# A change to a kernel

A Trainium2 kernel in raw Bass. Each change is traced through the code before it is run; then its result is given, and at the end why.

## The inputs

From the reference program:

~~~python
D_MODEL = 1024
BATCH = 1
SEQ = 512
DEPTH = 2
GRID_W = 64
N_MIXERS = 2
NA_HEADS = 16
NA_HEAD_DIM = D_MODEL // NA_HEADS
NA_KH = 8
NA_KW = 16
DA_HEADS = 8
DA_HEAD_DIM = D_MODEL // (2 * DA_HEADS)
Q_BLOCK = 128
T5_BUCKETS = 32
T5_MAX_DIST = 128
D_FF = 2816
CONV_WIDTH = 3
PLE_DIM = 256
N_NORMS = 5
N_A_LAYERS = (DEPTH + 1) // 2
N_B_LAYERS = DEPTH // 2
EPS = 1e-6
DEPTH_2 = 1
CHUNK = 64
HEAD_DIM = 64
N_MIX_HEADS = D_MODEL // HEAD_DIM
MLA_HEADS = N_MIX_HEADS // 4
RWKV_HEADS = (N_MIX_HEADS - MLA_HEADS) // 2
GDN_HEADS = N_MIX_HEADS - MLA_HEADS - RWKV_HEADS
RWKV_WIDTH = RWKV_HEADS * HEAD_DIM
MLA_WIDTH = MLA_HEADS * HEAD_DIM
GDN_WIDTH = GDN_HEADS * HEAD_DIM
MIX_WIDTH = RWKV_WIDTH + MLA_WIDTH + GDN_WIDTH
RWKV_DECAY_LORA = 64
RWKV_ICLR_LORA = 64
RWKV_GATE_LORA = 128
RWKV_GN_EPS = 64e-5
MLA_NOPE_DIM = 64
MLA_ROPE_DIM = 32
MLA_QK_DIM = MLA_NOPE_DIM + MLA_ROPE_DIM
MLA_V_DIM = HEAD_DIM
MLA_Q_LORA = 256
MLA_KV_LORA = 128
ROPE_BASE = 10000.0
def setup_inputs(seed=0):
    out = dict(first_inputs(seed))
    for name, value in second_inputs(seed + 1).items():
        if name != "x":
            out[name + "_2"] = value
    return out
def setup_inputs(seed=0):
    import zlib
    import numpy as np
    out = dict(_drawn_inputs(seed))
    spreads = {}
    factors = {'t5_table': 3.665,
     'ffn_conv_b': 3.503,
     'rwkv_w2_2': 8.0,
     'rwkv_a0_2': 8.0,
     'rwkv_k_k_2': 2.976,
     'rwkv_k_a_2': 2.774,
     'rwkv_gn_g_2': 8.0,
     'rwkv_gn_b_2': 53.357,
     'mla_q_norm_g_2': 8.0,
     'mla_w_uq_2': 2.777,
     'mla_kv_norm_g_2': 8.0,
     'mla_q_qk_g_2': 8.0,
     'mla_k_qk_g_2': 8.0,
     'gdn_o_norm_g_2': 7.171,
     'ln_ffn_g_2': 4.636,
     'rwkv_r_k_2': 2.807}
    for name, (base, spread) in spreads.items():
        noise = np.random.default_rng([zlib.crc32(name.encode()), seed]).standard_normal(out[name].shape)
        drawn = base * np.exp(spread * noise) if base else spread * noise
        out[name] = jnp.asarray(drawn.astype(out[name].dtype))
    for name, factor in factors.items():
        out[name] = (out[name] * factor).astype(out[name].dtype)
    return out
~~~

## The kernel

This version passes the check below. Parts that the changes do not touch are left out, as marked.

~~~python
import math
from collections import namedtuple
from contextlib import ExitStack
import numpy as np
import concourse.bass as bass
from concourse import mybir
F32 = mybir.dt.float32
F32R = mybir.dt.float32r
I32 = mybir.dt.int32
ALU = mybir.AluOpType
ACT = mybir.ActivationFunctionType
AX = mybir.AxisListType
LN_EXP = "natural_log_exp_and_others"
P = 128
S = 512
TT = S // P
D = 1024
DT = D // P
GRID_W, GRID_H = 64, 8
NA_HEADS, NA_KH, NA_KW = 16, 8, 16
QC = 16
NB = GRID_W // QC
# ... lines 23 to 29 left out
FT = FF // P
PLE_T = 2
FF2_T = 32
# ... lines 33 to 40 left out
BLK = 8
RING = 4
SLOTS = 4
FIRST = 3
# ... lines 45 to 48 left out
PARAMS = {}
# ... lines 50 to 57 left out
        PARAMS[name] = at
# ... lines 59 to 129 left out
class Program:
    def __init__(self, nc, ctx, dram):
        self.nc, self.dram = nc, dram
        self.sb = lambda name, shape, dt=F32: ctx.enter_context(nc.sbuf_tensor(name, shape, dt))
        with ExitStack() as under:
            self.qk_hi = under.enter_context(nc.sbuf_tensor("qk_hi", [P, 4, S], F32R))
        self.X = self.sb("X", [P, DT, S])
        self.H = self.sb("H", [P, DT, S])
        self.rstd = self.sb("rstd", [P, S])
        self.ring = self.sb("ring", [P, RING, BLK * P])
        self.par = self.sb("par", [P, N_PARAMS])
        self.const = self.sb("const", [P, N_CONSTS])
        self.ring_full = [ctx.enter_context(nc.semaphore(f"ring_full{i}")) for i in range(RING)]
        self.chunk_split = ctx.enter_context(nc.semaphore("chunk_split"))
# ... lines 144 to 146 left out
        self.chunk_done = ctx.enter_context(nc.semaphore("chunk_done"))
        self.g = 0
    def c(self, name, rows=slice(0, P)):
        at, n = CONSTS[name]
        return self.const[rows, at:at + n]
    def p(self, name, j=0, rows=slice(0, P)):
        return self.par[rows, PARAMS[name] + j:PARAMS[name] + j + 1]
    def refill(self, sp, n, after=0):
        w = self.dram["weights"]
        g0 = self.g + after
# ... lines 157 to 167 left out
class Stage:
    def __init__(self, prog, name):
        self.k, self.name, self.sems = prog, name, {}
    def __enter__(self):
        self.ctx = ExitStack()
# ... lines 173 to 181 left out
    def sem(self, name):
        self.sems[name] = self.k.nc.alloc_semaphore(f"{self.name}_{name}")
        return self.sems[name]
    def sb(self, name, shape, dt=F32):
        return self.ctx.enter_context(self.k.nc.sbuf_tensor(f"{self.name}_{name}", shape, dt))
# ... lines 187 to 195 stand in the diff
            self.w_hi = st.sb("w_hi", [P, slots, BLK * P], F32R)
            self.w_lo = st.sb("w_lo", [P, slots, BLK * P], F32R)
            self.r_hi = st.sb("r_hi", [P, rhs_slots or rhs_tiles, S], F32R)
# ... lines 199 to 205 stand in the diff
        return self.r_lo[:, n, :] if n < self.rhs_slots else self.more[n - self.rhs_slots][1]
    def round_chunk(self, act, turn, c):
        k, g = self.k, self.g0 + c
        act.wait_ge(k.ring_full[g % RING], turn * 16 + 16 * (g // RING + 1))
        if c >= self.slots:
            act.wait_ge(k.chunk_done, turn * RING + (g - self.slots + 1))
        act.activation(self.w_hi[:, c % self.slots, :], k.ring[:, g % RING, :], ACT.Copy).then_inc(self.w_rounded, 1)
    def split_chunk(self, dve, turn, c):
        k, g = self.k, self.g0 + c
        dve.wait_ge(self.w_rounded, turn * RING + (c + 1 - self.done_ahead))
        dve.tensor_tensor(self.w_lo[:, c % self.slots, :], k.ring[:, g % RING, :], self.w_hi[:, c % self.slots, :].bitcast(F32),
                          ALU.subtract).then_inc(k.chunk_split, 1)
    def round_rhs(self, act, src, slot):
        act.activation(self.hi(slot), src, ACT.Copy).then_inc(self.rhs_rounded, 1)
    def split_rhs(self, dve, src, slot, ready):
        dve.wait_ge(self.rhs_rounded, ready)
        dve.tensor_tensor(self.lo(slot), src, self.hi(slot).bitcast(F32),
                          ALU.subtract).then_inc(self.rhs_split, 1)
    def multiply(self, pe, psum, c, block, rhs_slot, start, stop):
        cols = slice(block * P, block * P + P)
        hi, lo = self.w_hi[:, c % self.slots, cols], self.w_lo[:, c % self.slots, cols]
        pe.matmul(psum, hi, self.hi(rhs_slot), start=start, stop=False)
        pe.matmul(psum, hi, self.lo(rhs_slot), start=False, stop=False)
        return pe.matmul(psum, lo, self.hi(rhs_slot), start=False, stop=stop)
def linker(eng, sem):
    count = [0]
    def link(ins):
        ins.then_inc(sem, 1)
        count[0] += 1
        eng.wait_ge(sem, count[0])
    return link
def load_weights(k, sp, g):
    sp.dma_start(k.ring[:, g, :], k.dram["weights"][g, :, :]).then_inc(k.ring_full[g], 16)
def load_start(k, sp):
    load_weights(k, sp, 0)
    for j in range(DT):
# ... lines 242 to 306 stand in the diff
        with eng.Fori(0, full // step) as turn:
# ... lines 308 to 333 stand in the diff
        if c >= ahead:
            split(0, c + SLOTS)
    with eng.Fori(0, n // RING - 2) as turn:
        for c in range(RING, 2 * RING):
            step(turn, c)
# ... lines 339 to 344 left out
def down_steps(eng, n, rhs, split, more=0, between=None):
    loops = n // RING - 2
# ... lines 347 to 355 left out
    for c in range((loops + 1) * RING, n):
        if c + 2 < n:
            rhs(0, c + 2)
        if c + SLOTS < n + more:
            split(0, c + SLOTS)
# ... lines 361 to 532 stand in the diff
    def evacuation(st, bank, tile_done, bank_free):
        gate, conv, gelu, value = (k.H[:, 2 * n:2 * n + 2, :] for n in range(4))
        step, gelu_done, mid_done = (st.sem(f"ffn{layer}_{n}") for n in ("step", "gelu_done", "mid_done"))
        def begin(dve):
            dve.sem_inc(mid_done, 2)
            dve.sem_inc(step, 1)
        def vector(dve, turn, j):
# ... lines 540 to 543 left out
            if j % 2:
                dve.tensor_tensor(value[:, b, :], bank(j), k.rstd[:, :], ALU.mult).then_inc(bank_free, 1)
# ... lines 546 to 567 left out
        def mid_ready(act, turn, c):
            act.wait_ge(mid_done, turn * 4 + (c + 3))
# ... lines 570 to 577 left out
def neighborhood(k, st, sp_, banks, sb, rhs, out):
    KEYS = GRID_H * KC
    PAIRS = NA_HEADS // 2
# ... lines 581 to 584 left out
    bias = sb("bias", [P, 4, NB, KEYS])
# ... lines 586 to 589 left out
    acc = banks[:, 0:3, :]
# ... lines 591 to 599 left out
    g0 = k.g
# ... lines 601 to 680 left out
        for _ in range(5):
# ... lines 682 to 707 left out
        last = PAIRS - 1
# ... lines 709 to 714 left out
        chunk((2, last), middle=lambda: scores(last, 1))
# ... lines 716 to 733 left out
        def split(c):
            sp_.split_chunk(dve, 0, c)
# ... lines 736 to 815 left out
        last = PAIRS - 1
# ... lines 817 to 882 left out
        last = PAIRS - 1
# ... lines 884 to 911 left out
    sq, ms = k.H[:, 4:6, :], k.H[:, 6:8, :]
# ... lines 913 to 916 left out
    acc = banks[:, 0:3, :]
# ... lines 918 to 921 left out
     halved, mixed, turned, t_free, weighed, o_out, squared, summed, ms_out, rs_done, normed, out_rounded, out_split, x_kept, qk_rounded, qk_split) = (st.sem(f"da_{n}") for n in (
         "x_squared", "gathered", "x_summed", "lned", "rstd_done", "evacuated", "lam_loaded", "prep", "lam_exped", "scored", "added",
         "maxed", "exped", "inverted", "halved", "mixed", "turned", "t_free", "weighed", "o_out", "squared", "summed", "ms_out",
         "rs_done", "normed", "out_rounded", "out_split", "x_kept", "qk_rounded", "qk_split"))
    rel_loaded = [st.sem(f"da_rel_loaded{n}") for n in range(2)]
    g0 = k.g + at
    def bank(c):
        return o_ps if c == FIRST else acc[:, c % 3, :]
# ... lines 930 to 933 left out
        first = blocks_before(n - 1) // DT if n else 0
# ... lines 935 to 1065 left out
        def split(c):
            sp_.split_chunk(dve, 0, at + c)
# ... lines 1068 to 1232 left out
    def round_x(act, j):
        act.activation(sp_.hi(rhs[j]), k.X[:, j, :], ACT.Copy, scale=k.p("g10", j)).then_inc(sp_.rhs_rounded, 1)
    def square_x(act, j):
        act.activation(k.H[:, j, :], k.X[:, j, :], ACT.Square).then_inc(x_squared, 1)
    def lo_x(dve, j):
        dve.wait_ge(sp_.rhs_rounded, rhs_at + j + 1)
        dve.scalar_tensor_tensor(out=sp_.lo(rhs[j]), in0=k.X[:, j, :], scalar=k.p("g10", j), in1=sp_.hi(rhs[j]).bitcast(F32),
                                 op0=ALU.mult, op1=ALU.subtract).then_inc(sp_.rhs_split, 1)
    def gather_x(dve, j):
        dve.wait_ge(x_squared, 2 * j + 2)
        dve.tensor_tensor(k.H[:, 2 * j, :], k.H[:, 2 * j, :], k.H[:, 2 * j + 1, :], ALU.add).then_inc(gathered, 1)
# ... lines 1244 to 1246 left out
AHEAD = 2
IN_SLOTS = 3
# ... lines 1249 to 1257 left out
    mid = sb("mid", [P, FT, S])
    proj_a = sb("proj_a", [P, 4, S])
    proj_b = mid[:, 4:8, :]
    pre, gate, prod = mid[:, 8:10, :], mid[:, 10:12, :], mid[:, 12:14, :]
# ... lines 1262 to 1265 left out
    g0 = k.g
    down_bank = [4, 5, 6, 7, 0, 1, 2, 3]
# ... lines 1268 to 1274 left out
    def out(o):
        return banks[:, down_bank[o], :]
    def chunk_done(eng, c):
        eng.wait_ge(k.chunk_done, g0 + c + 1)
    def up_done(eng, turn, j):
        eng.wait_ge(k.chunk_done, turn * 4 + (g0 + UP + j + 1))
    def out_done(eng, o):
        if o < DT - 1:
            eng.wait_ge(s["tile_done"], o + 1)
        else:
            chunk_done(eng, PB - 1)
# ... lines 1286 to 1292 left out
    ev = ffn_in_out(k, layer, mid)(st, up_bank, up_done, s["bank_free"])
    def sync(sp, pt_free=None, buffers_free=None):
        if pt_free:
            pt_free(sp)
        sp.dma_start(pt[:, :, :], k.dram["pT"][layer].rearrange("(t p) s -> p t s", p=P)).then_inc(s["pt_loaded"], 16)
        att.sync(sp, buffers_free) if buffers_free else att.sync(sp)
        k.refill(sp, GATE + DT - WO + (AHEAD + 1 if layer else 0), WO)
# ... lines 1300 to 1331 left out
        def up(turn, j, free=True, between=None):
# ... lines 1333 to 1340 left out
        def down(turn, c, start=False, stop=False):
# ... lines 1342 to 1348 left out
                    mm.then_inc(s["tile_done"], 1)
# ... lines 1350 to 1367 left out
        up(0, 3, free=False, between=lambda: mean_square(7, 1))
        up(0, 4, free=False)
        up(0, 5, free=False)
# ... lines 1371 to 1377 left out
        loops = (FT - 1) // RING - 1
# ... lines 1379 to 1523 left out
                    dve.tensor_tensor(k.X[:, j, :], k.X[:, j, :], m[:, j, :], ALU.add).then_inc(s["added"], 1)
# ... lines 1525 to 1529 left out
                dve.tensor_tensor(k.H[:, 0, :], k.H[:, 0, :], k.H[:, j, :], ALU.add).then_inc(s["gathered"], 1)
# ... lines 1531 to 1540 left out
        dve.sem_inc(s["bank_free"], 4)
# ... lines 1542 to 1596 left out
    def gpsimd(pool):
        ev.gpsimd(pool)
# ... lines 1599 to 1606 left out
        sp_ = Splitter(k, st, DT, DT + 2)
# ... lines 1608 to 1632 left out
            def _(sp):
                tail0.sync(sp)
                tail1.sync(sp, tail0.pt_free, tail0.buffers_free)
            @block.tensor
            def _(pe):
                tail0.tensor(pe)
                tail1.tensor(pe)
            @block.vector
            def _(dve):
                tail0.vector(dve)
                tail1.vector(dve)
            @block.scalar
            def _(act):
                tail0.scalar(act)
                tail1.scalar(act)
            @block.gpsimd
            def _(pool):
                tail0.gpsimd(pool)
                tail1.gpsimd(pool)
# ... lines 1652 to 1657 left out
class Ahead:
    def __init__(self, k, st, sp_, banks):
        self.k, self.sp_, self.banks = k, sp_, banks
        self.squared, self.gathered, self.summed, self.lned, self.rstd_done = (
            st.sem(f"ahead_{n}") for n in ("squared", "gathered", "summed", "lned", "rstd_done"))
        self.ctx = ExitStack()
    def place(self):
        k = self.k
        with ExitStack() as ctx:
            def sb(name, shape, dt=F32R):
                return ctx.enter_context(k.nc.sbuf_tensor(f"ahead_{name}", shape, dt))
            sb("under", [P, HYBRID_WORDS - LAYER_WORDS], F32)
            self.r_hi = sb("r_hi", [P, DT, S])
            self.w_hi, self.w_lo = (sb(name, [P, IN_SLOTS, BLK * P]) for name in ("w_hi", "w_lo"))
            self.r_lo = sb("r_lo", [P, DT, S])
# ... lines 1673 to 1675 left out
    def round_x(self, act, j):
        act.activation(self.r_hi[:, j, :], self.k.X[:, j, :], ACT.Copy, scale=self.k.p("ln_mix", j)).then_inc(self.sp_.rhs_rounded, 1)
    def square_x(self, act, j):
        act.activation(self.k.H[:, j, :], self.k.X[:, j, :], ACT.Square).then_inc(self.squared, 1)
    def lo_x(self, dve, j):
        dve.wait_ge(self.sp_.rhs_rounded, 2 * LAYER_RHS + j + 1)
        dve.scalar_tensor_tensor(out=self.r_lo[:, j, :], in0=self.k.X[:, j, :], scalar=self.k.p("ln_mix", j),
                                 in1=self.r_hi[:, j, :].bitcast(F32), op0=ALU.mult, op1=ALU.subtract).then_inc(self.sp_.rhs_split, 1)
    def gather_x(self, dve, j):
        dve.wait_ge(self.squared, j + 1)
        if j > 1:
            dve.wait_ge(self.gathered, j - 1)
        dve.tensor_tensor(self.k.H[:, 0, :], self.k.H[:, 0, :], self.k.H[:, j, :], ALU.add).then_inc(self.gathered, 1)
    def tensor(self, pe, pre_done):
        k, sp_ = self.k, self.sp_
# ... lines 1691 to 1702 left out
    def scalar(self, act, gate_added):
# ... lines 1704 to 1708 left out
        act.wait_ge(self.summed, 1)
        act.activation(k.rstd[:, :], self.banks[:, 6, :], ACT.Ln, scale=1.0 / D, bias=k.eps[:, 0:1]).then_inc(self.lned, 1)
        act.wait_ge(self.lned, 1)
        act.activation(k.rstd[:, :], k.rstd[:, :], ACT.Exp, scale=-0.5).then_inc(self.rstd_done, 1)
    def vector(self, dve):
        k, c = self.k, 2 * LAYER_CHUNKS + AHEAD
        dve.wait_ge(self.sp_.w_rounded, c + 1)
        dve.tensor_tensor(self.w_lo[:, AHEAD % IN_SLOTS, :], k.ring[:, c % RING, :], self.w_hi[:, AHEAD % IN_SLOTS, :].bitcast(F32),
                          ALU.subtract).then_inc(k.chunk_split, 1)
# ... lines 1718 to 1720 left out
def mixer_inputs(k, ahead, pi, kr, bi, ki, pc, rows2, cols):
    order = in2_order()
# ... lines 1723 to 1729 stand in the diff
        omm = st.sb("omm", [P, 11])
        omka = st.sb("omka", [P, MIX_T])
# ... lines 1732 to 1744 left out
        g0 = k.g
# ... lines 1746 to 1751 left out
        with k.nc.Block() as block:
            @block.sync
            def _(sp):
                k.refill(sp, IN_T - AHEAD - 1, AHEAD + 1)
            @block.tensor
            def _(pe):
# ... lines 1758 to 1927 left out
                        dve.sem_inc(s["bank_free"], 1)
                    else:
                        dve.tensor_tensor(pi[:, order[c], :], acc[:, c % 4, :], k.rstd[:, :], ALU.mult).then_inc(s["bank_free"], 1)
# ... lines 1931 to 2019 left out
def chunk_operators(k, pi, bi, kr, ki, mt, n0, pc, el, rows, cols):
# ... lines 2021 to 2023 left out
    PAIRS = 2 * MIX_T
# ... lines 2025 to 2038 left out
        ps = st.ps("ps", [P, 8, S])
# ... lines 2040 to 2050 left out
        def bank(i, n):
            if i == 0 and n < 6:
                n = (n + 4) % 6
            return SETUP[((0, 9, 20, 31, 42, 51)[i] + n) % 3]
# ... lines 2055 to 2609 left out
        self.ms = ms
# ... lines 2611 to 2616 left out
    def c(self, name, rows=slice(0, P)):
        at, n = MLA_CONSTS[name]
        return self.mc[rows, at:at + n]
def recurrence(k, mt, n0, qt, y0, pi, la):
# ... lines 2621 to 2623 left out
    with Stage(k, "rec") as st:
# ... lines 2625 to 2627 left out
        ready, stepped, y_done, added = (st.sem(n) for n in ("ready", "stepped", "y_done", "added"))
        loaded, weights_loaded, squared, scaled, silued, gq_done, trig, chain, sin_done, summed = (st.sem(n) for n in (
            "loaded", "weights_loaded", "squared", "scaled", "silued", "gq_done", "trig", "chain", "sin_done", "summed"))
        with k.nc.Block() as block:
# ... lines 2632 to 2693 left out
            def _(dve):
# ... lines 2695 to 2717 left out
                dve.tensor_scalar(la.gq, k.par[:, at:at + 2], MLA_QK ** -0.5, None, ALU.mult).then_inc(gq_done, 1)
# ... lines 2719 to 2725 left out
                dve.wait_ge(added, 2 * NCH)
# ... lines 2727 to 2729 left out
C3 = TWO_PI - C1 - C2
ROUND = 1.5 * 2 ** 23
# ... lines 2732 to 2738 stand in the diff
        ms = la.ms
        vt = st.sb("vt", [P, TT, 256])
        t2 = st.sb("t2", [P, 2, S])
        nmax, tot, inv = (st.sb(n, [P, 2, 2]) for n in ("nmax", "tot", "inv"))
        names = ("mean_done", "squared", "var_done", "ln_done", "rs_done", "o_mid", "o_done", "out_done", "a_ps", "a_out", "qk_sq", "v_ps", "v_out",
                 "cos_done", "sin_times", "roped", "normed", "scored", "masked", "maxed", "exped", "inverted", "w_done", "turned", "et_out",
                 "weighed", "tile_a", "tile_b", "added", "lat_ln", "lat_rs")
        s = {n: st.sem(n) for n in names}
# ... lines 2747 to 2755 left out
        misc = pi[r32, MISC, :]
        s_ps, t_ps, o_ps = a[:, 0:2, :], a[:, 2:4, :], ms[:, 1:3, :]
# ... lines 2758 to 2763 stand in the diff
            return a[:, 1 + w % 3, :]
# ... lines 2765 to 2771 stand in the diff
                    pe.wait_ge(s["squared"], w + 1)
                    if w >= 3:
                        pe.wait_ge(s["ln_done"], w - 2)
                    pe.matmul(sc(w), k.c("heads"), sq[order[w]], start=True, stop=True).then_inc(s["var_done"], 1)
                def up(u):
# ... lines 2777 to 2839 left out
                        mm.then_inc(s["tile_b"], 1)
# ... lines 2841 to 2918 left out
                out_b(5, 3)
                for m in range(7):
# ... lines 2921 to 2926 stand in the diff
                    act.wait_ge(s["var_done"], w + 1)
                    if w < 6:
                        n = order[w]
                        eps = 1 if n < MIX_T else 0
                        act.activation(sq[n], sc(w), ACT.Ln, scale=1.0 / 64, bias=k.eps[:, eps:eps + 1]).then_inc(s["ln_done"], 1)
# ... lines 2932 to 2937 left out
                    act.activation(nrs[at], sc(w), ACT.Ln, scale=1.0 / MLA_QK, bias=k.eps[:, 0:1]).then_inc(s["ln_done"], 1)
# ... lines 2939 to 2942 left out
                def head_square(n):
                    src = (q + key[0:2] + [misc])[n]
                    dst = nsq[n] if n < 5 else nsq[5][r32, :]
# ... lines 2946 to 3028 left out
                for n in range(2 * TT):
# ... lines 3030 to 3032 left out
                    if n in (1, 2, 3):
                        sp_.round_chunk(act, 0, n + 2)
                    elif n in (5, 6):
# ... lines 3036 to 3043 stand in the diff
                def evacuate(u):
                    dve.wait_ge(s["a_ps"], u + 1)
                    dst = (q + key)[u - 3]
                    dve.tensor_tensor(dst, va(u), la.rs_q if u < 6 else la.rs_kv, ALU.mult).then_inc(s["a_out"], 1)
# ... lines 3048 to 3059 left out
                    dve.tensor_tensor(sq[n], y[n], gate, ALU.mult).then_inc(s["out_done"], 1)
# ... lines 3061 to 3092 left out
                    dve.tensor_tensor(k.X[:, m, :], k.X[:, m, :], acc[m % 2], ALU.add).then_inc(s["added"], 1)
# ... lines 3094 to 3136 left out
                for n in range(2 * TT):
# ... lines 3138 to 3143 left out
                    if n in (1, 2, 3):
                        sp_.split_chunk(dve, 0, n + 2)
                    elif n in (5, 6):
                        sp_.split_chunk(dve, 0, n + 1)
# ... lines 3148 to 3182 stand in the diff
        pi = sb("pi", [P, IN_T, S])
        bi = sb("bi", [P, MIX_T, S])
        kr = sb("kr", [P, MIX_T, TT, 2, P])
# ... lines 3186 to 3188 left out
        with ExitStack() as ctx2:
            def sb2(name, shape):
                return ctx2.enter_context(k.nc.sbuf_tensor(name, shape, F32))
# ... lines 3192 to 3194 left out
            mixer_inputs(k, ahead, pi, kr, bi, ki, pc, rows2, cols)
            ahead.ctx.close()
            mt, n0 = sb2("mt", [P, 2 * MIX_T, NCH, CHUNK]), sb2("n0", [P, 2 * MIX_T, NCH, CHUNK])
            rows = [pi[:, R_WA, :], pi[:, R_G, :], rows2]
# ... lines 3199 to 3208 stand in the diff
        k.eps = k.sb("eps", [P, 4])
        with Stage(k, "eps") as st:
            with nc.Block() as block:
                @block.vector
                def _(dve):
                    for j, v in enumerate((EPS, GN_EPS, -math.pi / 2, 0.0)):
                        dve.memset(k.eps[:, j:j + 1], v)
        with ExitStack() as both:
            banks = both.enter_context(nc.psum_tensor("l_banks", [P, 8, S], F32))
            ahead = layers(k, banks)
# ... lines 3219 to 3279 left out
    first = np.clip(query - NA_KW // 2, 0, GRID_W - NA_KW)
# ... lines 3281 to 3307 left out
    dram = {n: nc.dram_tensor(n, a.shape, mybir.dt.from_np(a.dtype), kind="ExternalInput").ap()
            for n, a in arrays.items()}
    dram["outT"] = nc.dram_tensor("outT", (D, S), F32, kind="ExternalOutput").ap()
# ... lines 3311 to 3313 left out
~~~

## The check

Each version is built for the chip and then run in the instruction-level simulator with its race detector on. The run must end, and the outputs must be finite and agree with the reference within bounds. A version can fail by a data race, a semaphore race, a deadlock, NaN or inf, wrong values, a read of memory that it has not written, or a refusal by the build. The simulator fills memory that was never written with NaN and refuses most reads of bytes that still belong to an earlier tile. The race detector takes semaphore waits and drains, with what follows from them, as order. Queue order serves between TensorE's matmuls and transposes, except in the row-tile case below; on another engine it does not order a compute instruction's write after an earlier compute instruction's read, whatever the distance. It also counts as data races, when nothing orders them, two engines on one PSUM bank and 32-partition quadrant, reads included; two matmuls from different row tiles of one tiling mode into one bank and quadrant; and two Pool instructions in which different Q7 cores both read or both write the same 16 partitions, the cores being counted from each operand's start partition. A wait on an engine's compute instruction covers its earlier compute instructions. Most reads of SBUF or PSUM bytes last written under another tensor's name are refused, padding included.

## Change 1, to the kernel above

~~~diff
--- before.py
+++ after.py
@@ -187,9 +187,9 @@
     def ps(self, name, shape):
         return self.ctx.enter_context(self.k.nc.psum_tensor(f"{self.name}_{name}", shape, F32))
 class Splitter:
-    def __init__(self, k, st, rhs_tiles, rhs_slots=None, slots=SLOTS, ahead=None):
+    def __init__(self, k, st, rhs_tiles, rhs_slots=None, slots=SLOTS, ahead=None, done_ahead=0, prefix=""):
         self.k, self.g0, self.rhs_slots, self.slots = k, k.g, rhs_slots or rhs_tiles, slots
-        self.done_ahead = AHEAD + 1 if ahead else 0
+        self.done_ahead = done_ahead
         if ahead:
             self.w_hi, self.w_lo, self.r_hi, self.r_lo = ahead.w_hi, ahead.w_lo, ahead.r_hi, ahead.r_lo
         else:
@@ -199,7 +199,7 @@
             self.r_lo = st.sb("r_lo", [P, rhs_slots or rhs_tiles, S], F32R)
         self.more = []
         self.w_rounded, self.rhs_rounded, self.rhs_split = (
-            st.sem(n) for n in ("w_rounded", "rhs_rounded", "rhs_split"))
+            st.sem(prefix + n) for n in ("w_rounded", "rhs_rounded", "rhs_split"))
     def hi(self, n):
         return self.r_hi[:, n, :] if n < self.rhs_slots else self.more[n - self.rhs_slots][0]
     def lo(self, n):
@@ -242,65 +242,6 @@
         sp.dma_start(k.X[:, j, :], k.dram["xT"][j * P:j * P + P, :]).then_inc(k.x_loaded[j], 16)
     for g in range(1, RING):
         load_weights(k, sp, g)
-def keep_busy(pe, k, bank, n):
-    for _ in range(n):
-        pe.matmul(bank, k.c("ones"), k.const[:, 0:S], start=True, stop=True)
-class Front:
-    def __init__(self, k, st, splitter, rhs=None, pre=None, ms=None):
-        self.k, self.s, self.rhs, self.pre = k, splitter, rhs, pre
-        if pre:
-            self.ms = ms if ms is not None else st.ps("ms", [P, 2, S])
-            self.squared, self.gathered, self.summed, self.lned, self.rstd_done = (
-                st.sem(n) for n in ("squared", "gathered", "summed", "lned", "rstd_done"))
-    def scalar(self, act):
-        k, s = self.k, self.s
-        s.round_chunk(act, 0, 0)
-        for j in range(DT):
-            if self.pre:
-                act.activation(s.r_hi[:, j, :], k.X[:, j, :], ACT.Copy, scale=k.p(self.pre, j)).then_inc(s.rhs_rounded, 1)
-            else:
-                s.round_rhs(act, self.rhs[:, j, :], j)
-        for c in range(1, s.slots):
-            s.round_chunk(act, 0, c)
-        if self.pre:
-            for j in range(DT):
-                act.activation(k.H[:, j, :], k.X[:, j, :], ACT.Square).then_inc(self.squared, 1)
-    def scalar_rstd(self, act):
-        k = self.k
-        if self.pre:
-            act.preload_act_table_set(LN_EXP)
-            act.wait_ge(self.summed, 1)
-            act.activation(k.rstd[:, :], self.ms[:, 1, :], ACT.Ln, scale=1.0 / D, bias=k.eps[:, 0:1]).then_inc(self.lned, 1)
-            act.wait_ge(self.lned, 1)
-            act.activation(k.rstd[:, :], k.rstd[:, :], ACT.Exp, scale=-0.5).then_inc(self.rstd_done, 1)
-    def vector(self, dve):
-        k, s = self.k, self.s
-        s.split_chunk(dve, 0, 0)
-        for j in range(DT):
-            if self.pre:
-                dve.wait_ge(s.rhs_rounded, j + 1)
-                dve.scalar_tensor_tensor(out=s.r_lo[:, j, :], in0=k.X[:, j, :], scalar=k.p(self.pre, j),
-                                         in1=s.r_hi[:, j, :].bitcast(F32), op0=ALU.mult,
-                                         op1=ALU.subtract).then_inc(s.rhs_split, 1)
-            else:
-                s.split_rhs(dve, self.rhs[:, j, :], j, j + 1)
-        s.split_chunk(dve, 0, 1)
-        s.split_chunk(dve, 0, 2)
-        if self.pre:
-            for j in range(1, DT):
-                dve.wait_ge(self.squared, j + 1)
-                if j > 1:
-                    dve.wait_ge(self.gathered, j - 1)
-                dve.tensor_tensor(k.H[:, 0, :], k.H[:, 0, :], k.H[:, j, :], ALU.add).then_inc(self.gathered, 1)
-        if s.slots > 3:
-            s.split_chunk(dve, 0, 3)
-    def vector_rstd(self, dve):
-        if self.pre:
-            dve.wait_ge(self.rstd_done, 1)
-    def tensor_after(self, pe):
-        if self.pre:
-            pe.wait_ge(self.gathered, DT - 1)
-            pe.matmul(self.ms[:, 1, :], self.k.c("ones"), self.k.H[:, 0, :], start=True, stop=True).then_inc(self.summed, 1)
 def turns(eng, n, step=4):
     full = n // step * step
     if full:
@@ -308,26 +249,6 @@
             yield turn * step, step
     if n > full:
         yield full, n - full
-def slots_ahead(eng, n, split, step=None, first=None):
-    loops = max((n - SLOTS) // RING - 1, 0)
-    if first:
-        first(eng)
-    for c in range(min(RING, n)):
-        if step:
-            step(0, c)
-        if c + SLOTS < n:
-            split(0, c + SLOTS)
-    if loops:
-        with eng.Fori(0, loops) as turn:
-            for c in range(RING, 2 * RING):
-                if step:
-                    step(turn, c)
-                split(turn, c + SLOTS)
-    for c in range((loops + 1) * RING, n):
-        if step:
-            step(0, c)
-        if c + SLOTS < n:
-            split(0, c + SLOTS)
 def up_steps(eng, n, split, step, rhs, ahead=0):
     for c in range(RING):
         step(0, c)
@@ -361,172 +282,6 @@
 class Evacuation:
     def __init__(self, vector=None, scalar=None, gpsimd=None, begin=None, mid_ready=None):
         self.vector, self.scalar, self.gpsimd, self.begin, self.mid_ready = vector, scalar, gpsimd, begin, mid_ready
-def project(k, name, n_tiles, rhs, evacuation, pre=None):
-    with Stage(k, name) as st:
-        sp_ = Splitter(k, st, DT)
-        front = Front(k, st, sp_, rhs, pre)
-        acc = st.ps("acc", [P, 4, S])
-        bank_free = st.sem("bank_free")
-        g0 = k.g
-        def tile_done(eng, turn, j):
-            eng.wait_ge(k.chunk_done, turn * 4 + (g0 + j + 1))
-        ev = evacuation(st, lambda j: acc[:, j % 4, :], tile_done, bank_free)
-        with k.nc.Block() as block:
-            @block.sync
-            def _(sp):
-                k.refill(sp, n_tiles)
-            @block.tensor
-            def _(pe):
-                def tile(turn, j, first=False, between=None):
-                    pe.wait_ge(bank_free, turn * 4 + (j + 1))
-                    pe.wait_ge(k.chunk_split, turn * 4 + (g0 + j + 1))
-                    for b in range(DT):
-                        if first:
-                            pe.wait_ge(sp_.rhs_split, b + 1)
-                        mm = sp_.multiply(pe, acc[:, j % 4, :], j, b, b, b == 0, b == DT - 1)
-                        if between and b == DT // 2:
-                            between(pe)
-                    mm.then_inc(k.chunk_done, 1)
-                if g0:
-                    keep_busy(pe, k, acc[:, 3, :], 4)
-                for j in range(4):
-                    tile(0, j, first=j == 0)
-                    if j == 1:
-                        front.tensor_after(pe)
-                with pe.Fori(0, n_tiles // 4 - 1) as turn:
-                    for j in range(4):
-                        tile(turn, j + 4)
-                for j in range(n_tiles // 4 * 4, n_tiles):
-                    tile(0, j)
-            @block.vector
-            def _(dve):
-                if ev.begin:
-                    ev.begin(dve)
-                dve.sem_inc(bank_free, 4)
-                front.vector(dve)
-                slots_ahead(dve, n_tiles, lambda turn, c: sp_.split_chunk(dve, turn, c),
-                          ev.vector and (lambda turn, j: ev.vector(dve, turn, j)), front.vector_rstd)
-            @block.scalar
-            def _(act):
-                if not pre:
-                    act.preload_act_table_set(LN_EXP)
-                front.scalar(act)
-                slots_ahead(act, n_tiles, lambda turn, c: sp_.round_chunk(act, turn, c),
-                          ev.scalar and (lambda turn, j: ev.scalar(act, turn, j)), front.scalar_rstd)
-            if ev.gpsimd:
-                @block.gpsimd
-                def _(pool):
-                    ev.gpsimd(pool)
-        k.g += n_tiles
-def up_down(k, name, n_up, n_down, evacuation, mid, pre):
-    with Stage(k, name) as st:
-        sp_ = Splitter(k, st, DT, DT + 2)
-        banks = st.ps("banks", [P, 8, S])
-        front = Front(k, st, sp_, None, pre, banks[:, 6:8, :])
-        bank_free, tile_done, added, stored = (st.sem(n) for n in ("bank_free", "tile_done", "added", "stored"))
-        g0, g1 = k.g, k.g + n_up
-        down_bank = [4, 5, 6, 7, 0, 1, 2, 3]
-        def bank(j):
-            return banks[:, j % 4, :]
-        def out(o):
-            return banks[:, down_bank[o], :]
-        def up_done(eng, turn, j):
-            eng.wait_ge(k.chunk_done, turn * 4 + (g0 + j + 1))
-        def out_done(eng, o):
-            if o < DT - 1:
-                eng.wait_ge(tile_done, o + 1)
-            else:
-                eng.wait_ge(k.chunk_done, g1 + n_down)
-        ev = evacuation(st, bank, up_done, bank_free)
-        with k.nc.Block() as block:
-            @block.sync
-            def _(sp):
-                k.refill(sp, n_up + n_down)
-                for o in range(DT):
-                    sp.wait_ge(added, o + 1)
-                    sp.dma_start(k.dram["outT"][o * P:o * P + P, :], k.X[:, o, :]).then_inc(stored, 16)
-                sp.wait_ge(stored, 16 * DT)
-            @block.tensor
-            def _(pe):
-                def up(turn, j, first=False):
-                    pe.wait_ge(bank_free, turn * 4 + (j + 1))
-                    pe.wait_ge(k.chunk_split, turn * 4 + (g0 + j + 1))
-                    for b in range(DT):
-                        if first:
-                            pe.wait_ge(sp_.rhs_split, b + 1)
-                        mm = sp_.multiply(pe, bank(j), j, b, b, b == 0, b == DT - 1)
-                    mm.then_inc(k.chunk_done, 1)
-                def down(turn, c, start=False, stop=False):
-                    pe.wait_ge(sp_.rhs_split, turn * RING + (DT + c + 1))
-                    pe.wait_ge(k.chunk_split, turn * RING + (g1 + c + 1))
-                    for o in range(DT):
-                        if start and o >= 4:
-                            pe.wait_ge(bank_free, n_up + o - 3)
-                        mm = sp_.multiply(pe, out(o), n_up + c, o, DT + c % 2, start, stop)
-                        if stop and o < DT - 1:
-                            mm.then_inc(tile_done, 1)
-                    mm.then_inc(k.chunk_done, 1)
-                keep_busy(pe, k, banks[:, 3, :], 4)
-                for j in range(8):
-                    up(0, j, first=j == 0)
-                    if j == 1:
-                        front.tensor_after(pe)
-                with pe.Fori(0, n_up // 4 - 2) as turn:
-                    for j in range(8, 12):
-                        up(turn, j)
-                for c in range(RING):
-                    down(0, c, start=c == 0)
-                loops = (n_down - 1) // RING - 1
-                with pe.Fori(0, loops) as turn:
-                    for c in range(RING, 2 * RING):
-                        down(turn, c)
-                for c in range((loops + 1) * RING, n_down):
-                    down(0, c, stop=c == n_down - 1)
-            @block.vector
-            def _(dve):
-                if ev.begin:
-                    ev.begin(dve)
-                dve.sem_inc(bank_free, 4)
-                front.vector(dve)
-                front.vector_rstd(dve)
-                def rhs(turn, c):
-                    sp_.split_rhs(dve, mid[:, turn * RING + c, :], DT + c % 2, turn * RING + (DT + c + 1))
-                up_steps(dve, n_up, lambda turn, c: sp_.split_chunk(dve, turn, c), lambda turn, j: ev.vector(dve, turn, j),
-                         rhs)
-                down_steps(dve, n_down, rhs, lambda turn, c: sp_.split_chunk(dve, turn, n_up + c))
-                for o in range(DT):
-                    out_done(dve, o)
-                    dve.tensor_tensor(k.X[:, o, :], k.X[:, o, :], out(o), ALU.add).then_inc(added, 1)
-            @block.scalar
-            def _(act):
-                front.scalar(act)
-                front.scalar_rstd(act)
-                def rhs(turn, c):
-                    if c >= 2:
-                        act.wait_ge(k.chunk_done, turn * RING + (g1 + c - 1))
-                    ev.mid_ready(act, turn, c)
-                    sp_.round_rhs(act, mid[:, turn * RING + c, :], DT + c % 2)
-                up_steps(act, n_up, lambda turn, c: sp_.round_chunk(act, turn, c), lambda turn, j: ev.scalar(act, turn, j),
-                         rhs)
-                down_steps(act, n_down, rhs, lambda turn, c: sp_.round_chunk(act, turn, n_up + c))
-        k.g += n_up + n_down
-def scaled_out(k, dst, scales=None):
-    def evacuation(st, bank, tile_done, bank_free):
-        def vector(dve, turn, j):
-            tile_done(dve, turn, j)
-            scale = 1.0 if scales is None else k.par[:, bass.ds(turn * 4 + (j + PARAMS[scales]), 1)]
-            dve.scalar_tensor_tensor(out=dst[:, turn * 4 + j, :], in0=bank(j), scalar=scale,
-                                     in1=k.rstd[:, :], op0=ALU.mult, op1=ALU.mult).then_inc(bank_free, 1)
-        return Evacuation(vector)
-    return evacuation
-def added_out(k):
-    def evacuation(st, bank, tile_done, bank_free):
-        def vector(dve, turn, j):
-            tile_done(dve, turn, j)
-            dve.tensor_tensor(k.X[:, turn * 4 + j, :], k.X[:, turn * 4 + j, :], bank(j),
-                              ALU.add).then_inc(bank_free, 1)
-        return Evacuation(vector)
-    return evacuation
 def ffn_in_out(k, layer, mid):
     cw = [PARAMS[f"cw{layer}{j}"] for j in range(3)]
     cb = PARAMS[f"cb{layer}"]
@@ -1723,7 +1478,7 @@
     shifted = [c for c in range(IN_T) if order[c] not in (MISC, G_GATE, G_GATE + 1, G_GATE + 2, M_Q, M_Q + 1, M_KV)]
     with Stage(k, "in2") as st:
         st.sb("ahead", [P, AHEAD_WORDS])
-        sp_ = Splitter(k, st, DT, slots=IN_SLOTS, ahead=ahead)
+        sp_ = Splitter(k, st, DT, slots=IN_SLOTS, ahead=ahead, done_ahead=AHEAD + 1)
         acc, side = ahead.banks[:, 0:4, :], ahead.banks[:, 4:8, :]
         bank_a, bank_b, bank_c, bank_d = (side[:, n, :] for n in range(4))
         raw1 = st.sb("raw1", [P, S])
@@ -2732,7 +2487,142 @@
 PI_BELOW = float(np.nextafter(np.float32(math.pi), np.float32(0)))
 OUT_SLOTS = 3
 OUT_A = [5, 6, 7, 0, 1, 2]
-def mixer_tail(k, pi, y, la):
+def relu_squared(k, mid):
+    def evacuation(st, bank, tile_done, bank_free):
+        relu = k.H[:, 0:4, :]
+        relu_free = st.sem("relu_free")
+        def begin(dve):
+            dve.sem_inc(relu_free, 4)
+        def vector(dve, turn, j):
+            tile_done(dve, turn, j)
+            dve.wait_ge(relu_free, turn * 4 + (j + 1))
+            dve.scalar_tensor_tensor(out=relu[:, j % 4, :], in0=bank(j), scalar=0.0, in1=k.rstd[:, :],
+                                     op0=ALU.max, op1=ALU.mult).then_inc(bank_free, 1)
+        def scalar(act, turn, j):
+            act.wait_ge(bank_free, turn * 4 + (j + 5))
+            act.activation(mid[:, turn * 4 + j, :], relu[:, j % 4, :], ACT.Square).then_inc(relu_free, 1)
+        def mid_ready(act, turn, c):
+            act.wait_ge(relu_free, turn * 4 + (c + 5))
+        return Evacuation(vector, scalar, begin=begin, mid_ready=mid_ready)
+    return evacuation
+class Network:
+    def __init__(self, k):
+        self.k = k
+        with ExitStack() as ctx:
+            def sb(name, shape, dt=F32R):
+                return ctx.enter_context(k.nc.sbuf_tensor(f"net_{name}", shape, dt))
+            self.r_hi = sb("r_hi", [P, DT + 2, S])
+            self.w_hi = sb("w_hi", [P, SLOTS, BLK * P])
+            self.r_lo = sb("r_lo", [P, DT + 2, S])
+            sb("pad_r", [P, 2 * S])
+            self.w_lo = sb("w_lo", [P, SLOTS, BLK * P])
+            sb("pad_w", [P, S])
+            self.mid = sb("mid", [P, FF2_T, S], F32)
+    def begin(self, st, added, free):
+        k = self.k
+        self.added, self.free = added, free
+        self.g0, self.g1 = k.g, k.g + FF2_T
+        self.sp_ = Splitter(k, st, DT, DT + 2, ahead=self, prefix="net_")
+        names = ("squared", "gathered", "summed", "lned", "rstd_done", "bank_free", "tile_done", "out_added", "stored")
+        self.s = {n: st.sem(f"net_{n}") for n in names}
+        self.ev = relu_squared(k, self.mid)(st, self.bank, self.up_done, self.s["bank_free"])
+    def bank(self, j):
+        return self.free[j % 4]
+    def out(self, o):
+        return self.free[(4 + o) % DT]
+    def up_done(self, eng, turn, j):
+        eng.wait_ge(self.k.chunk_done, turn * 4 + (self.g0 + j + 1))
+    def round_x(self, act, j):
+        act.wait_ge(self.added, DT + j + 1)
+        act.activation(self.r_hi[:, j, :], self.k.X[:, j, :], ACT.Copy, scale=self.k.p("ln_ffn", j)).then_inc(self.sp_.rhs_rounded, 1)
+    def square_x(self, act, j):
+        act.activation(self.k.H[:, j, :], self.k.X[:, j, :], ACT.Square).then_inc(self.s["squared"], 1)
+    def lo_x(self, dve, j):
+        dve.wait_ge(self.sp_.rhs_rounded, j + 1)
+        dve.scalar_tensor_tensor(out=self.r_lo[:, j, :], in0=self.k.X[:, j, :], scalar=self.k.p("ln_ffn", j),
+                                 in1=self.r_hi[:, j, :].bitcast(F32), op0=ALU.mult, op1=ALU.subtract).then_inc(self.sp_.rhs_split, 1)
+    def gather_x(self, dve, j):
+        dve.wait_ge(self.s["squared"], j + 1)
+        if j > 1:
+            dve.wait_ge(self.s["gathered"], j - 1)
+        dve.tensor_tensor(self.k.H[:, 0, :], self.k.H[:, 0, :], self.k.H[:, j, :], ALU.add).then_inc(self.s["gathered"], 1)
+    def sync(self, sp):
+        for o in range(DT):
+            sp.wait_ge(self.s["out_added"], o + 1)
+            sp.dma_start(self.k.dram["outT"][o * P:o * P + P, :], self.k.X[:, o, :]).then_inc(self.s["stored"], 16)
+        sp.wait_ge(self.s["stored"], 16 * DT)
+    def tensor(self, pe):
+        k, sp_ = self.k, self.sp_
+        def up(turn, j):
+            if j >= 4:
+                pe.wait_ge(self.s["bank_free"], turn * 4 + (j - 3))
+            pe.wait_ge(k.chunk_split, turn * 4 + (self.g0 + j + 1))
+            for b in range(DT):
+                mm = sp_.multiply(pe, self.bank(j), j, b, b, b == 0, b == DT - 1)
+            mm.then_inc(k.chunk_done, 1)
+        def down(turn, c, start=False, stop=False):
+            pe.wait_ge(sp_.rhs_split, turn * RING + (DT + c + 1))
+            pe.wait_ge(k.chunk_split, turn * RING + (self.g1 + c + 1))
+            for o in range(DT):
+                if start and o >= 4:
+                    pe.wait_ge(self.s["bank_free"], FF2_T + o - 7)
+                mm = sp_.multiply(pe, self.out(o), FF2_T + c, o, DT + c % 2, start, stop)
+                if stop and o < DT - 1:
+                    mm.then_inc(self.s["tile_done"], 1)
+            mm.then_inc(k.chunk_done, 1)
+        for b in range(DT):
+            pe.wait_ge(sp_.rhs_split, b + 1)
+            for j in range(FIRST):
+                if b == 0:
+                    pe.wait_ge(k.chunk_split, self.g0 + j + 1)
+                    pe.wait_ge(self.added, DT + j + 1)
+                mm = sp_.multiply(pe, self.bank(j), j, b, b, b == 0, b == DT - 1)
+                if b == DT - 1:
+                    mm.then_inc(k.chunk_done, 1)
+        pe.wait_ge(self.s["gathered"], DT - 1)
+        pe.matmul(self.free[7], k.c("ones"), k.H[:, 0, :], start=True, stop=True).then_inc(self.s["summed"], 1)
+        for j in range(FIRST, 8):
+            up(0, j)
+        with pe.Fori(0, FF2_T // 4 - 2) as turn:
+            for j in range(8, 12):
+                up(turn, j)
+        for c in range(RING):
+            down(0, c, start=c == 0)
+        loops = (FF2_T - 1) // RING - 1
+        with pe.Fori(0, loops) as turn:
+            for c in range(RING, 2 * RING):
+                down(turn, c)
+        for c in range((loops + 1) * RING, FF2_T):
+            down(0, c, stop=c == FF2_T - 1)
+    def vector(self, dve):
+        k, sp_ = self.k, self.sp_
+        self.ev.begin(dve)
+        dve.wait_ge(self.s["rstd_done"], 1)
+        def rhs(turn, c):
+            sp_.split_rhs(dve, self.mid[:, turn * RING + c, :], DT + c % 2, turn * RING + (DT + c + 1))
+        up_steps(dve, FF2_T, lambda turn, c: sp_.split_chunk(dve, turn, c), lambda turn, j: self.ev.vector(dve, turn, j), rhs)
+        down_steps(dve, FF2_T, rhs, lambda turn, c: sp_.split_chunk(dve, turn, FF2_T + c))
+        for o in range(DT):
+            if o < DT - 1:
+                dve.wait_ge(self.s["tile_done"], o + 1)
+            else:
+                dve.wait_ge(k.chunk_done, self.g1 + FF2_T)
+            dve.tensor_tensor(k.X[:, o, :], k.X[:, o, :], self.out(o), ALU.add).then_inc(self.s["out_added"], 1)
+    def scalar(self, act):
+        k, sp_ = self.k, self.sp_
+        act.preload_act_table_set(LN_EXP)
+        act.wait_ge(self.s["summed"], 1)
+        act.activation(k.rstd[:, :], self.free[7], ACT.Ln, scale=1.0 / D, bias=k.eps[:, 0:1]).then_inc(self.s["lned"], 1)
+        act.wait_ge(self.s["lned"], 1)
+        act.activation(k.rstd[:, :], k.rstd[:, :], ACT.Exp, scale=-0.5).then_inc(self.s["rstd_done"], 1)
+        def rhs(turn, c):
+            if c >= 2:
+                act.wait_ge(k.chunk_done, turn * RING + (self.g1 + c - 1))
+            self.ev.mid_ready(act, turn, c)
+            sp_.round_rhs(act, self.mid[:, turn * RING + c, :], DT + c % 2)
+        up_steps(act, FF2_T, lambda turn, c: sp_.round_chunk(act, turn, c), lambda turn, j: self.ev.scalar(act, turn, j), rhs)
+        down_steps(act, FF2_T, rhs, lambda turn, c: sp_.round_chunk(act, turn, FF2_T + c))
+def mixer_end(k, pi, y, la, net):
     with Stage(k, "mt") as st:
         sp_ = Splitter(k, st, DT, slots=OUT_SLOTS)
         a = st.ps("a", [P, 5, S])
@@ -2758,6 +2648,8 @@
         acc = [a[:, 4, :], ms[:, 0, :]]
         last = [a[:, 4, :], ms[:, 0, :], a[:, 0, :], a[:, 1, :], a[:, 2, :], a[:, 3, :], ms[:, 1, :], ms[:, 2, :]]
         g0 = k.g
+        k.g += DT
+        net.begin(st, s["added"], last)
         def va(u):
             return (a[:, 4, :], a[:, 0, :], ms[:, 0, :])[u % 3]
         def sc(w):
@@ -2765,7 +2657,8 @@
         with k.nc.Block() as block:
             @block.sync
             def _(sp):
-                k.refill(sp, DT)
+                k.refill(sp, DT + 2 * FF2_T, -DT)
+                net.sync(sp)
             @block.tensor
             def _(pe):
                 def var(w):
@@ -2921,6 +2814,7 @@
                     out_b(m, 4)
                 out_b(7, 3)
                 out_b(7, 4)
+                net.tensor(pe)
             @block.scalar
             def _(act):
                 def ln(w):
@@ -3036,8 +2930,16 @@
                         sp_.round_chunk(act, 0, n + 1)
                     if n == TT + 1:
                         heads_out(0)
+                net.sp_.round_chunk(act, 0, 0)
                 empty(2 * TT - 1)
+                net.sp_.round_chunk(act, 0, 1)
                 heads_out(1)
+                net.sp_.round_chunk(act, 0, 2)
+                for m in range(DT):
+                    net.round_x(act, m)
+                    net.square_x(act, m)
+                net.sp_.round_chunk(act, 0, 3)
+                net.scalar(act)
             @block.vector
             def _(dve):
                 link = linker(dve, s["inverted"])
@@ -3148,35 +3050,28 @@
                     if n == TT + 1:
                         dve.wait_ge(sp_.rhs_rounded, 7)
                         dve.tensor_tensor(sp_.r_lo[:, 3, :], o_ps[:, 0, :], sp_.r_hi[:, 3, :].bitcast(F32), ALU.subtract).then_inc(sp_.rhs_split, 1)
+                net.sp_.split_chunk(dve, 0, 0)
+                net.sp_.split_chunk(dve, 0, 1)
                 dve.wait_ge(sp_.rhs_rounded, 8)
                 dve.tensor_tensor(sp_.r_lo[:, 4, :], o_ps[:, 1, :], sp_.r_hi[:, 4, :].bitcast(F32), ALU.subtract).then_inc(sp_.rhs_split, 1)
-                for m in range(DT):
-                    if m == DT - 1:
-                        dve.wait_ge(k.chunk_done, g0 + DT)
-                    else:
-                        dve.wait_ge(s["tile_b"], m + 1)
-                    dve.tensor_tensor(k.X[:, m, :], k.X[:, m, :], last[m], ALU.add).then_inc(s["added"], 1)
-                dve.wait_ge(s["added"], 2 * DT)
-        k.g += DT
-def relu_squared(k, mid):
-    def evacuation(st, bank, tile_done, bank_free):
-        relu = k.H[:, 0:4, :]
-        relu_free = st.sem("relu_free")
-        def begin(dve):
-            dve.sem_inc(relu_free, 4)
-        def vector(dve, turn, j):
-            tile_done(dve, turn, j)
-            dve.wait_ge(relu_free, turn * 4 + (j + 1))
-            dve.scalar_tensor_tensor(out=relu[:, j % 4, :], in0=bank(j), scalar=0.0, in1=k.rstd[:, :],
-                                     op0=ALU.max, op1=ALU.mult).then_inc(bank_free, 1)
-        def scalar(act, turn, j):
-            act.wait_ge(bank_free, turn * 4 + (j + 5))
-            act.activation(mid[:, turn * 4 + j, :], relu[:, j % 4, :], ACT.Square).then_inc(relu_free, 1)
-        def mid_ready(act, turn, c):
-            act.wait_ge(relu_free, turn * 4 + (c + 5))
-        return Evacuation(vector, scalar, begin=begin, mid_ready=mid_ready)
-    return evacuation
+                net.sp_.split_chunk(dve, 0, 2)
+                for m in range(DT + 1):
+                    if m < DT:
+                        if m == DT - 1:
+                            dve.wait_ge(k.chunk_done, g0 + DT)
+                        else:
+                            dve.wait_ge(s["tile_b"], m + 1)
+                        dve.tensor_tensor(k.X[:, m, :], k.X[:, m, :], last[m], ALU.add).then_inc(s["added"], 1)
+                    if m:
+                        net.lo_x(dve, m - 1)
+                    if m > 2:
+                        net.gather_x(dve, m - 2)
+                net.gather_x(dve, DT - 1)
+                net.sp_.split_chunk(dve, 0, 3)
+                net.vector(dve)
+        k.g += 2 * FF2_T
 def hybrid(k, ahead):
+    net = Network(k)
     with ExitStack() as ctx:
         def sb(name, shape):
             return ctx.enter_context(k.nc.sbuf_tensor(name, shape, F32))
@@ -3199,10 +3094,7 @@
             chunk_operators(k, pi, bi, kr, ki, mt, n0, pc, el, rows, cols)
             la = Latent(pi, bi, ki, kr, ctx.enter_context(k.nc.psum_tensor("la_ms", [P, 3, S], F32)))
             recurrence(k, mt, n0, [bi[:, i, :] for i in range(MIX_T)] + [gk[:, i, :] for i in range(MIX_T)], (v, gv), pi, la)
-        mixer_tail(k, pi, y, la)
-    with ExitStack() as ctx:
-        mid = ctx.enter_context(k.nc.sbuf_tensor("mid", [P, FF2_T, S], F32))
-        up_down(k, "ff", FF2_T, FF2_T, relu_squared(k, mid), mid, "ln_ffn")
+        mixer_end(k, pi, y, la, net)
 def build(nc, dram):
     with ExitStack() as ctx:
         k = Program(nc, ctx, dram)
~~~

### Trace

1. Hunks in order.
 - `Splitter.__init__`: `done_ahead` becomes an argument, and `prefix` renames three semaphores.
 - Removed: `keep_busy`, `Front`, `slots_ahead`, `project`, `up_down`, `scaled_out`, `added_out`.
 - `mixer_inputs`: passes `done_ahead=AHEAD + 1`.
 - `relu_squared` moves up, its body unchanged. The new `Network` has buffers `net_r_hi`, `net_w_hi`, `net_r_lo`, `net_w_lo`, `net_mid`, semaphores `net_*`, and banks taken from `last`.
 - `mixer_tail` becomes `mixer_end`: `k.g += DT`, `net.begin`, one refill of `DT + 2 * FF2_T`, and net code added on every engine but GpSimd.
 - `hybrid`: builds `Network(k)`, drops the `mid` tensor and the `up_down` call.

2. `done_ahead`. Before, any `ahead` gave `AHEAD + 1` = 3. The in2 splitter now passes 3 explicitly. The net splitter passes `ahead=self` and leaves 0, so `split_chunk` waits `w_rounded >= c + 1`, and `net_w_rounded` gets one increment per `round_chunk` starting at chunk 0. The counts match.

3. Removed helpers. Is any still called? The printed remainder calls none of them. Some callers' lines are left out, so nothing is concluded about those. `up_steps` and `down_steps`, which `Network` uses, stay.

4. Chunk numbering. Let the value of `k.g` on entry be G. `sp_` and `g0` take G, then `k.g += DT` makes G+8, and `net.begin` takes `self.g0` = G+8 and `self.g1` = G+40. `refill(sp, 72, -DT)` computes `g0 = self.g + after` = G, so it covers 8 + 64 chunks. At the end `k.g += 2 * FF2_T` gives G+72, the old total. Net chunk 0 uses the ring slot of out chunk 4; the loop places rounds for out chunks up to 7 ahead of the net rounds, and DVE likewise. `chunk_split` comes from DVE alone, in chunk order. These counts close.

5. Banks handed over. `bank(j)` is `last[j % 4]`: a4, ms0, a0, a1. The first three tiles wait `added >= DT + j + 1`, which is 9, 10, 11; the earlier eight additions account for 8, so the final additions out of `last[0..2]` are done. Tile 3 has no `added` wait. Could it overwrite `last[3]` before DVE reads it? PE has already waited `rhs_split >= 8`; `lo_x(7)` is issued by DVE after `m = 7`'s addition, and a wait on an engine's compute instruction covers its earlier compute instructions. Bank 3 and `last[7]`, used for the mean square, are therefore free.

6. Statistics. ACT does `round_x(m)` after `added >= 9 + m`, then `square_x(m)`. DVE's gathers run 1 to 6 in the loop and 7 after it, each waiting on `squared` and the previous `gathered`. PE waits `gathered >= 7`, sums, and ACT makes `rstd` and raises `rstd_done`. DVE waits for 1 there. All of it progresses.

7. `bank_free`, starting value. The removed `up_down` had `dve.sem_inc(bank_free, 4)`, so after tile j was evacuated the value was j + 5. In `Network.vector` the only start-up is `self.ev.begin(dve)`, which is `dve.sem_inc(relu_free, 4)`. No printed line adds 4 to `net_bank_free`; the semaphore is new in `net.begin`, and the omitted lines are unchanged from before `net` existed. It therefore starts at 0, and after tile j it is j + 1.

8. Which waits were rebased? PE: `if j >= 4: wait_ge(bank_free, turn * 4 + (j - 3))`. Tile 4 waits 1, the evacuation of tile 0: right for a start of 0. Down: `FF2_T + o - 7`, for o = 4 gives 29, tile 28's evacuation, and o = 7 gives 32: right. ACT in `relu_squared.scalar`: `act.wait_ge(bank_free, turn * 4 + (j + 5))`. Tile 0 waits 5, which with a start of 0 means the evacuation of tile 4. That wait was not rebased.

9. Is this merely late, or stuck? DVE's `vector` waits `relu_free >= j + 1` with `relu_free` started at 4.
 - j = 0, 1, 2, 3: waits 1 to 4, all met at once; `bank_free` climbs to 4.
 - j = 4: DVE waits `relu_free >= 5`. The fifth increment comes only from ACT's Square of tile 0.
 - ACT, first step of `up_steps` (`for c in range(RING): step(0, c)`): waits `bank_free >= 5`. The fifth increment comes only from DVE's tile 4.
 
 Each waits for the other. A middle trip or the last (tile 31 would want 36 while the most ever reached is 32) is never met either.

10. Could another instruction break it? `relu_free` is incremented only by `begin` and `Square`; `bank_free` only by `vector`. PE runs on to tile 7 at most, waiting `bank_free >= 4` there, and then tile 8 waits 5 as well. SP waits for `out_added`. Nothing supplies the missing count.

11. Overlaid memory. `Network.__init__` allocates inside an `ExitStack` that closes at once, so its bytes coincide with `pi` and what follows. r_hi is 20 KiB, w_hi 16, r_lo 20, a 4 KiB pad, w_lo 16, a 2 KiB pad, mid 64: 142 KiB. Net chunk 0 is written to `w_hi` before `empty(2 * TT - 1)`. Does something there still read those bytes? The slot lies at 20 KiB, `pi` tiles 10 and 11 if `pi` starts at the same base; which operands live there late is in left-out lines. The pads suggest placement around live tensors, but that remains undetermined and gives no finding.

12. Weighing. The one proven fault is the circular wait of step 9, certain on every schedule: `relu_squared.scalar` still counts from an initial 4 that went away with `up_down`. A race over the overlaid bytes could be met earlier, but no printed line shows one. The forecast is that execution stops in the network's up phase, after four tiles are evacuated, with DVE, ACT and PE waiting for ever.

Verdict before the run: it deadlocks (chance of passing: 3 in 100).

### Result

The version deadlocked.

~~~text
DeadlockException: Deadlock detected!
simulate(): machine quiescent with 42 timeline(s) still parked — deadlock:
  core 0 I-14871: parked on SemWait { wait: SyncWait { sync_type: semaphore, id: 104, ant_name: Some("chunk_split"), wait_mode: sem_ge_imm, wait_value: Some(256), wait_reg: None }, receive_overhead_ns: 29 }
  core 0 I-
~~~

## Trying a fix

Steps 8 and 9 found it: `relu_squared.scalar` waits `j + 5` on `net_bank_free`, which starts at 0. `chunk_split` 256 fits `self.g0 + 5`, net chunk 4, likely with `self.g0` 251: ACT stops before rounding it, so DVE cannot split it. The message is cut there.

~~~diff
--- before.py
+++ after.py
@@ -2500,5 +2500,5 @@
                                      op0=ALU.max, op1=ALU.mult).then_inc(bank_free, 1)
         def scalar(act, turn, j):
-            act.wait_ge(bank_free, turn * 4 + (j + 5))
+            act.wait_ge(bank_free, turn * 4 + (j + 1))
             act.activation(mid[:, turn * 4 + j, :], relu[:, j % 4, :], ACT.Square).then_inc(relu_free, 1)
         def mid_ready(act, turn, c):
~~~

With `j + 1` the Square of tile j waits for exactly that tile's evacuation, and tile 31 waits for 32, the final count. The waits of PE already assume a start of 0, so adding 4 to the semaphore would release banks early. `relu_free` keeps its own start of 4, which `mid_ready` expects. No memory moves. The remaining risk is a race over the overlaid bytes or a later fault in the down phase that the stop hid. Chance of passing: 88 in 100.

The patched version passed the check.

The run confirms that nothing hangs, races or gives wrong values in the check; the patched version was not run on a chip. The one changed wait cures the fault: it still orders each Square after its own tile's evacuation and gives up neither an overlap nor any part of the change. The value 251 for `self.g0` rests on left-out lines, and the try marks it as likely.

## Why change 1 failed

The rule comes from the code: a wait must be reachable by increments that do not themselves depend on it. Before the change the removed `up_down` ran `dve.sem_inc(bank_free, 4)`, which made `j + 5` in `relu_squared.scalar` mean that tile j was evacuated. A chip would hang too, since its engines run their own streams and meet only through semaphores.

The trace in hindsight. The verdict before the run was right. Steps 7 and 8 decided it: start 0 against ACT's `j + 5`.

Step 9 is false in "`bank_free` climbs to 4" and in placing DVE at "j = 4": after tile 0 DVE runs `split(0, c + SLOTS)` and waits `w_rounded >= 5`, with 4 given, so `bank_free` stops at 1. Step 10's "PE runs on to tile 7 at most ... and then tile 8 waits 5" gives a bound that is never reached: PE stops at tile 4 on `chunk_split >= g0 + 5`. Its "SP waits for `out_added`" likely does not hold: `k.refill(sp, DT + 2 * FF2_T, -DT)` comes first, and with net chunk 4 unsplit a ring of four slots cannot take the remaining chunks, so SP should still be in the refill, whose waits are in left-out lines. Step 12's "after four tiles are evacuated" should be one.

Step 11's overlay doubt rests on left-out lines; the patched version leaves that layout as it is, and the simulator found no fault in it.

To carry over. When a stage is rewritten and a semaphore's initial credit is dropped, recheck every wait on it, including those in helpers moved unchanged such as `relu_squared`. Then walk each engine's order, interleaved chunk splits included, to see where it stops.
